# A change to a kernel

A Trainium2 kernel in raw Bass. Each change is traced through the code before it is run; then its result is given, and at the end why.

## The inputs

From the reference program:

~~~python
D_MODEL = 1024
BATCH = 1
SEQ = 512
DEPTH = 1
GRID_W = 64
CTX_LEN = 256
N_MOD = 6
DIFF_HEADS = 4
DIFF_DH = 64
DIFF_VD = 2 * DIFF_DH
ATTN_WIDTH = DIFF_HEADS * DIFF_VD
HY_WIDTH = D_MODEL - ATTN_WIDTH
HY_ORDER = 2
HY_DIRS = 2
HY_EMB_DIM = 33
HY_BANDS = (HY_EMB_DIM - 1) // 2
HY_FILTER_ORDER = 64
HY_DECAY_TARGET = 1e-2
HY_FAST_DECAY_PCT = 0.3
HY_SLOW_DECAY_PCT = 1.5
Q_COLS = DIFF_HEADS * 2 * DIFF_DH
K_COLS = Q_COLS
V_COLS = ATTN_WIDTH
HY_COLS = (HY_ORDER + 1) * HY_WIDTH
IN_COLS = Q_COLS + K_COLS + V_COLS + HY_COLS
MIX_WIDTH = ATTN_WIDTH + HY_WIDTH
D_FF = 2816
SHORT_CONV = 3
ROPE_BASE = 10000.0
QBLOCK = 128
EPS = 1e-6
F32 = jnp.float32
MEM_LEN = 256
MIX_WIDTH_2 = D_MODEL
HGRN_WIDTH = MIX_WIDTH_2 // 2
MLSTM_WIDTH = MIX_WIDTH_2 - HGRN_WIDTH
HGRN_HEADS = 4
HGRN_HEAD_DIM = HGRN_WIDTH // HGRN_HEADS
MLSTM_HEADS = 4
MLSTM_HEAD_DIM = MLSTM_WIDTH // MLSTM_HEADS
CONV_WIDTH = 5
XATTN_HEADS = 4
XATTN_HEAD_DIM = D_MODEL // XATTN_HEADS
CHUNK = 64
def setup_inputs(seed=0):
    out = dict(first_inputs(seed))
    for name, value in second_inputs(seed + 1).items():
        if name != "x":
            out[name + "_2"] = value
    return out
def setup_inputs(seed=0):
    import zlib
    import numpy as np
    out = dict(_drawn_inputs(seed))
    spreads = {}
    factors = {'norm_mix': 8.0,
     'norm_ffn': 8.0,
     'lam_q1': 8.0,
     'lam_k1': 8.0,
     'lam_q2': 3.715,
     'lam_k2': 24.747,
     'subln': 8.0,
     'hy_conv_b': 8.0,
     'hy_freq': 8.0,
     'hy_norm': 8.0,
     'ffn_conv_b': 8.0,
     'norm_xattn_2': 8.0,
     'norm_mem_2': 7.825,
     'hgrn_norm_2': 2.779,
     'mlstm_conv_b_2': 8.0,
     'mlstm_norm_2': 3.15,
     'norm_mlp_2': 6.518}
    for name, (base, spread) in spreads.items():
        noise = np.random.default_rng([zlib.crc32(name.encode()), seed]).standard_normal(out[name].shape)
        drawn = base * np.exp(spread * noise) if base else spread * noise
        out[name] = __import__('jax').numpy.asarray(drawn.astype(out[name].dtype))
    for name, factor in factors.items():
        out[name] = (out[name] * factor).astype(out[name].dtype)
    return out
~~~

## The kernel

This version passes the check below. Parts that the changes do not touch are left out, as marked.

~~~python
import math
from contextlib import ExitStack
import concourse.bass as bass
from concourse import mybir
import numpy as np
F32 = mybir.dt.float32
I32 = mybir.dt.int32
ALU = mybir.AluOpType
ACT = mybir.ActivationFunctionType
AX = mybir.AxisListType.X
P = 128
D = 1024
L = 512
CTX = 256
MEM = 256
KD = D // P
NT = L // P
HEADS = 4
# ... lines 19 to 22 left out
HC = HW // P
# ... lines 24 to 46 left out
CONSTS = [("ident", 128), ("swap", 128), ("neg_t", 4)]
CCOL = {}
NCON = 0
for _n, _w in CONSTS:
# ... lines 51 to 56 stand in the diff
STEP_MOD = {13: 8, 15: 9, 16: 10}
O_STEPS = {6: 0, 10: 1, 14: 2}
NORM_O_STEPS = {7: 0, 11: 1, 15: 2}
# ... lines 60 to 79 left out
def job_plan():
# ... lines 81 to 84 left out
    for n, (o, c, m) in enumerate(SPECTRA):
        j += [f"KE{c}_{o}_{m}"]
        if n == 1:
            j += ["mods_1"]
        j += [f"KO{c}_{o}_{m}"]
        if n == 1:
# ... lines 91 to 98 stand in the diff
            j += [f"s_{n // NT}_{n % NT}_{m}_{e}" for m in (1, 0) for e in range(2)]
        if n in O_STEPS and n < HEADS * NT:
            j += [f"o_{O_STEPS[n]}"]
        if 2 <= n < HEADS * NT + 2:
            j += [f"wt_{(n - 2) // NT}_{(n - 2) % NT}_{e}" for e in range(2)]
        if n in HY_STEPS:
            j += [f"hy_{HY_STEPS[n]}"]
# ... lines 106 to 221 left out
def operand_plan():
    rest = [(n, k) for n in ("hx1", "hc", "mix", "ffn", "xg", "hx", "mix2", "mem", "xa", "ao", "mlp") for k in range(KD)]
    return {k: i for i, k in enumerate(rest)}
def norm_plan():
    n = [("norm_x", KD), ("norm_ctx", KD)]
    n += [(f"norm_o_{h}", 1) for h in range(HEADS)]
    n += [("norm_hy", HC)]
    n += [("norm_ffn", KD), ("norm_mix2", KD), ("norm_mid", KD)]
    n += [(f"norm_ho_{h}", 1) for h in range(HEADS)]
    n += [("norm_mem", KD), ("norm_xa", KD), ("norm_mlp", KD), ("norm_fin", KD)]
    out, at = {}, 0
    for name, k in n:
# ... lines 234 to 239 stand in the diff
    f32 = np.float32
    taps = np.concatenate([np.arange(0, L, 2), np.arange(1, L, 2)])
    half = 2 * np.arange(L // 2) + 1
    odd = np.concatenate([half, 2 * L - half])
    arg = turns(taps, half, 2 * L)
# ... lines 245 to 254 stand in the diff
    slabs, slab_list = slab_plan()
    norms = norm_plan()
# ... lines 257 to 261 left out
    with ExitStack() as ctx:
        def sb(name, shape, dt=F32):
            return ctx.enter_context(nc.sbuf_tensor(name, shape, dt))
        sems = {}
        def sem(name):
            if name not in sems:
                sems[name] = ctx.enter_context(nc.semaphore(name))
            return sems[name]
# ... lines 270 to 278 left out
        ones = sb("ones", [P, P])
# ... lines 280 to 293 left out
        neg_taps = sb("neg_taps", [P, NT])
# ... lines 295 to 297 left out
        PS = [ctx.enter_context(nc.psum_tensor(f"bank{b}", [P, 512], F32)) for b in range(8)]
        def word_of(a):
            return 512 * a + (GAP if a >= GAP_AT else 0)
        def tiles(a, n):
            return arena[:, word_of(a):word_of(a) + 512 * n].rearrange("p (a b) -> p a b", b=512)
        def parts(name, a, n):
            return nc.alloc_sbuf_tensor_at(name, [P, n, 512], R32, offset=arena_at + 4 * word_of(a))[:]
        def tile(a):
            return arena[:, word_of(a):word_of(a) + 512]
        def words(a, n):
            return arena[:, word_of(a):word_of(a) + n]
# ... lines 309 to 311 left out
        def cc(name):
            a, b = CCOL[name]
# ... lines 314 to 321 stand in the diff
        Kim = [tiles(20 + 9 * o, 4) for o in range(2)]
        u = tiles(34, 12)
        Psum_f = [tiles(34, 4), tiles(42, 4)]
        Diff_f = [tiles(38, 4), tiles(52, 4)]
        raw = tiles(34, 4)
# ... lines 327 to 329 left out
        w4 = words(46, 2048)
        kall = words(46, HEADS * KEYS).rearrange("p (m t) -> p m t", m=HEADS)
        qT = tiles(52, 4)
        hc = words(52, KD * CTX).rearrange("p (k t) -> p k t", k=KD)
        delta = words(56, 2048)
        vall = tiles(56, 6)
        kc_rows = tiles(60, 2)
        posT, w123 = tile(60), tile(61)
# ... lines 338 to 344 stand in the diff
        sin_u, sin_n = tile(70), tile(71)
        hT = [tile(72), tile(73), tile(74)]
# ... lines 347 to 350 left out
        cos, sin = tile(82), tile(83)
        wT = [tiles(66, 3), tiles(80, 3)]
        abuf = [words(8 + 3 * i, 2 * KEYS).rearrange("p (m t) -> p m t", m=2) for i in range(2)]
# ... lines 354 to 389 left out
        xg_lo = [parts("xg_lo_26", 26, 6)[:, k, :] for k in range(6)] + [parts("xg_lo_14", 14, 2)[:, k, :] for k in range(2)]
# ... lines 391 to 397 left out
        def mD(h, c):
            return mD_b[h % 2] if c == "b" else [tile(24 + n) for n in range(NT)]
# ... lines 400 to 406 stand in the diff
        mix2_lo, mix2_hi = parts("mix2_lo", 50, 8), parts("mix2_hi", 42, 8)
        memT, hm, kmem = (words(a, KD * MEM).rearrange("p (k t) -> p k t", k=KD) for a in (16, 20, 28))
        hm_lo, hm_hi = (parts(n, a, 4).rearrange("p a c -> p (a c)").rearrange("p (k t) -> p k t", k=KD)
                        for n, a in (("hm_lo", 20), ("hm_hi", 24)))
        vmem = words(32, 2 * D).rearrange("p (t e) -> p t e", t=2)
        qx = tiles(36, 8)
        xk_rows = words(58, 2 * D).rearrange("p (t e) -> p t e", t=2)
        pT = tiles(44, 2)
        pbuf = [tile(46), tile(47)]
        ao_lo, ao_hi = parts("ao_lo", 24, 8), parts("ao_hi", 16, 8)
# ... lines 417 to 422 left out
        sq_ready, sq_used, sq_added = sem("sq_ready"), sem("sq_used"), sem("sq_added")
        rstd_ready, normed = sem("rstd_ready"), sem("normed")
        def full(eng, name):
            eng.wait_ge(psum_full, jobs[name] + 1)
            return PS[jobs[name] % 8]
        def done(eng, name):
            eng.wait_ge(psum_full, jobs[name] + 1)
        def free(ins, name):
            ins.then_inc(psum_free[jobs[name] % 8], 1)
        def evicted(eng, name):
            eng.wait_ge(psum_free[jobs[name] % 8], jobs[name] // 8 + 1)
        def conditions(s):
            return 2 if s < 4 else 1
        def loaded(eng, name, parts_=1):
            eng.wait_ge(sem("ld_" + name), 16 * parts_)
        w_hi, w_lo = sem("w_hi"), sem("w_lo")
# ... lines 439 to 463 left out
        norm_acc = {"norm_ctx": 51, "norm_hy": 60, "norm_ffn": 80, "norm_mid": 80, "norm_mix2": 81, "norm_mem": 83, "norm_xa": 83, "norm_mlp": 83, "norm_fin": 83}
        norm_names = list(norms)
        sq_list = []
        for name, (first, n) in norms.items():
            if name == "norm_mid":
                sq_list += [(pair, k, n) for k in range(n) for pair in ("norm_mid", "norm_mix2")]
# ... lines 470 to 479 stand in the diff
            return [(hp, lev) for hp in range(2) for lev in [0] + LEVELS + [256, 512]]
        def far_buffers(lev):
# ... lines 482 to 492 left out
        def _(sp):
            def load(dst, src, name):
                sp.dma_start(dst, src).then_inc(sem("ld_" + name), 16)
# ... lines 496 to 510 left out
            def put(s, dst, src):
                h = dst.shape[1] // 2
                for a, b in ((0, h), (h, dst.shape[1])):
                    sp.dma_start(dst[:, a:b], src[:, a:b]).then_inc(w_landed[s % 2], 16)
            def slab(kind, n, w, c0):
                s = slabs[kind, n][0]
                if slab_list[s - 2][:2] in LOW_TILES:
                    sp.wait_ge(w_lo, 2 * split_no[slab_list[s - 2][:2]] + 2)
                elif (kind, n) == ("mod", 2):
                    sp.wait_ge(sem("mod_read"), 1)
# ... lines 521 to 533 left out
            load(tiles(82, 2), io["rope"].rearrange("(a p) t -> p a t", p=P), "rope")
# ... lines 535 to 539 left out
            for m in range(HC):
                done(sp, f"hy_{HC + m}")
                sp.dma_start(ring_columns("hy", 2, m)[0], rows(io["w_in"], 2560 + P * m, P)).then_inc(sem(f"ld_hy_columns{m}"), 16)
# ... lines 543 to 552 stand in the diff
            up_v = io["ffn_w_up"].rearrange("(k p) (a c) -> p k a c", p=P, a=2)
            def up_slab(s, n):
                k = k8(s).rearrange("p k (a c) -> p k a c", a=2)
                for a in range(2):
                    src = up_v[:, :, a, 256 * n:256 * n + 256] if isinstance(n, int) else up_v[:, :, a, bass.ds(256 * n, 256)]
                    sp.dma_start(k[:, :, a, :], src).then_inc(w_landed[s % 2], 16)
# ... lines 559 to 564 left out
            for half in range(2):
# ... lines 566 to 570 left out
                with sp.Fori(0, count // 2 - 1) as i:
                    for n in range(2, 4):
                        sp.wait_ge(psum_full, j0 + 4 * (n - 1) + 8 * i)
# ... lines 574 to 582 left out
            sp.wait_ge(normed, sum(norms["norm_mid"]))
            sp.dma_start(x_rest, x).then_inc(sem("x_away"), 16)
            for n in range(3, RING + 1):
                slab("in2", n, io["w_in_2"], 512 * COLUMNS[PROJECTIONS[n - 3]])
            for n in range(RING + 1, 9):
                c0 = 512 * COLUMNS[PROJECTIONS[n - 3]]
                for m in range(HC):
                    done(sp, f"{PROJECTIONS[n - 4]}_{m}")
                    sp.dma_start(ring_columns("in2", n, m)[0], rows(io["w_in_2"], c0 + P * m, P)).then_inc(sem(f"ld_columns{m}"), 16)
            sp.wait_ge(sem("gate_a"), 2)
            sp.dma_start(gate_rows, m_R[0:64, :]).then_inc(sem("gate_rows"), 16)
            done(sp, "ho_3")
            sp.wait_ge(sem("gate_rows"), 16)
            for h in range(1, HEADS):
                for d in range(2):
                    sp.dma_start(br_rows[h - 1][d], gate_rows[32 * d + h].partition_broadcast(P)).then_inc(sem(f"ld_br{h}{d}"), 16)
# ... lines 599 to 601 left out
            sp.wait_ge(sem("x_away"), 16)
# ... lines 603 to 616 left out
            with sp.Fori(0, MQ) as q:
                for n in range(4):
                    sp.wait_ge(psum_full, j0 + 4 * (n - 1) + 16 * q)
# ... lines 620 to 622 left out
            for k in range(KD):
                sp.wait_ge(normed, first + k + 1)
                sp.dma_start(out_dram[P * k:P * k + P, :], hx[:, k, :]).then_inc(sem("stored"), 16)
            sp.wait_ge(sem("stored"), 16 * KD)
        @block.tensor
        def _(pe):
# ... lines 629 to 635 left out
            def begin(name):
                assert jobs[name] == nxt[0], (name, jobs[name], nxt[0])
                return open_bank(name)
            def end(ins):
                ins.then_inc(psum_full, 1)
                nxt[0] += 1
            def landed(kind, n):
                s = slabs[kind, n][0]
                pe.wait_ge(w_landed[s % 2], landings(s))
                return W[:, s % 2, :].rearrange("p (k c) -> p k c", k=KD)
# ... lines 646 to 651 stand in the diff
                    i = sq_at[name, n - 1]
                    pe.wait_ge(sq_ready, i + 1)
                    end(mm(ps[:, 0:width], ones[:], sq[i % 2][:, 0:width], start=False, stop=True))
                    return
                for k in range(n):
                    i = sq_at[name, k]
                    pe.wait_ge(sq_ready, i + 1)
                    ins = mm(ps[:, 0:width], ones[:], sq[i % 2][:, 0:width], start=k == 0, stop=k == n - 1)
# ... lines 660 to 713 left out
            def first_products(kind, op, x2, width=L, middle=None, at=KD, lows=0):
                w = split_slab(kind, 0)
                hi, lo = (lambda k, m, w_=w_: w_[:, k, P * m:P * m + P] for w_ in w)
                together([open_bank(f"{kind}_{m}") for m in range(4)], hi, lo, x2,
                         lambda k: pe.wait_ge(x_hi, operand_no[op, k] + 1), lambda k: operand(op, k), end, middle, at, width, lows)
# ... lines 719 to 802 left out
            for n, (o, c, m) in enumerate(SPECTRA):
                pe.wait_ge(sem("filter_ready"), NT * (o + 1))
                src = (Psum_f if c == "re" else Diff_f)[o]
                f0 = (256 if c == "im" else 0) + P * m
# ... lines 807 to 827 left out
            def context_keys():
                for t in range(2):
                    evicted(pe, f"kct_{t}")
                for n in range(2):
                    ps = begin(f"kc_{n}")
                    for i in range(4):
# ... lines 834 to 856 stand in the diff
                    operand(op, k)
                    ins = mm3(ps[:], hi[:, k, a:a + P], lo[:, k, a:a + P], w[0][:, k, :], w[1][:, k, :], k == 0, k == KD - 1)
# ... lines 859 to 861 left out
            for m in range(2):
                split_product(f"hy_{m}", w_hy0, m, "hx1", (hx1_hi, hx1_lo))
# ... lines 864 to 914 left out
            for o in range(2):
# ... lines 916 to 918 left out
                for c in range(HC):
                    pe.wait_ge(sem("fold_done"), 2 * (HC * o + c + 1))
                    for t, ps in enumerate(banks):
# ... lines 922 to 925 left out
                if o == 0:
                    head_output(HEADS - 1)
# ... lines 928 to 941 stand in the diff
                loaded(pe, "idft")
                for c in range(HC):
# ... lines 944 to 961 left out
            def up_jobs(half, u_, i, first=False):
# ... lines 963 to 966 left out
                if u_ == 0:
# ... lines 968 to 971 left out
                    together([PS[n % 8] for n in js], hi, lo, (xn_hi, xn_lo), lambda k: pe.wait_ge(x_hi, operand_no["ffn", k] + 1),
# ... lines 973 to 1280 left out
            def mlp_part(first, q):
                for n in range(4):
# ... lines 1283 to 1286 left out
                    if n == 0:
# ... lines 1288 to 1290 left out
                        together([PS[j % 8] for j in js], hi, lo, (mlp_hi, xn_lo), lambda k: pe.wait_ge(x_hi, operand_no["mlp", k] + 1),
# ... lines 1292 to 1310 left out
        def _(act):
            A = nc.scalar.activation
            def copy(out, name, src):
                full(act, name)
                free(A(out, src, ACT.Copy), name)
            def log_exp_tables():
                act.preload_act_table_set("natural_log_exp_and_others")
            def split_w(kind, n, halves=(0, 1)):
                s = slabs[kind, n][0]
                act.wait_ge(w_landed[s % 2], landings(s))
                if s >= 2 and slab_list[s - 2][:2] in LOW_TILES:
                    done(act, slab_list[s - 2][2])
                for i in halves:
                    s_, a, b = slab_halves(kind, n)[i]
                    A(high_half(kind, n, i), W[:, s_, a:b], ACT.Copy).then_inc(w_hi, 1)
            def split_columns(n, m):
# ... lines 1327 to 1333 left out
                A(hi, w, ACT.Copy).then_inc(sem("columns_hi"), 1)
# ... lines 1335 to 1337 left out
            def square_tile(name, k, src, width=L, scale=None):
                i = sq_at[name, k]
                if i >= 2:
# ... lines 1341 to 1343 left out
                    elif pname not in norm_acc:
                        act.wait_ge(sq_used, sq_count[i - 2])
                    elif pk:
                        act.wait_ge(sq_added, sq_count[i - 2])
                dst = tile(norm_acc[name]) if name in norm_acc and k == 0 else sq[i % 2]
                A(dst[:, 0:width], src, ACT.Square, **({} if scale is None else {"scale": scale})).then_inc(sq_ready, 1)
# ... lines 1350 to 1357 left out
            def norm_factor(name, width=L, features=D):
# ... lines 1359 to 1364 left out
                A(rstd[:, 0:width], rstd[:, 0:width], ACT.Exp, scale=-0.5).then_inc(rstd_ready, 1)
# ... lines 1366 to 1374 left out
            A(silu[:, :, 6:8], pc("cc", 0, 16).rearrange("p (k c) -> p k c", c=2), ACT.Silu).then_inc(sem("silu_ready"), 1)
# ... lines 1376 to 1388 left out
            def decays(o):
                for i in range(8 * o, 8 * o + 8):
# ... lines 1391 to 1400 left out
                    A(dec[i % 2], delta[:, 512 * (2 * o + d):512 * (2 * o + d) + 512], ACT.Exp,
                      scale=neg_taps[:, t:t + 1]).then_inc(sem("dec_ready"), 1)
# ... lines 1403 to 1411 left out
            def high_inputs(tiles_):
                for k in tiles_:
                    act.wait_ge(normed, norms["norm_x"][0] + k + 1)
# ... lines 1415 to 1424 left out
            for k in range(KD):
                act.wait_ge(normed, norms["norm_ctx"][0] + k + 1)
# ... lines 1427 to 1473 left out
            def output_copied(h):
                if h:
                    act.wait_ge(normed, norms[f"norm_o_{h - 1}"][0] + 1)
# ... lines 1477 to 1480 left out
            def split_hyena(n, m):
# ... lines 1482 to 1488 left out
                A(hi, w, ACT.Copy).then_inc(sem("hy_columns_hi"), 1)
# ... lines 1490 to 1505 left out
            for o in range(2):
                if o:
                    mod_rows_out(11)
# ... lines 1509 to 1515 stand in the diff
                    for h in range(HEADS):
                        act.wait_ge(normed, sum(norms[f"norm_o_{h}"]))
# ... lines 1518 to 1520 left out
            norm_stat("norm_hy", lambda k: u[:, k, :], features=HW, before=lambda k: act.wait_ge(sem("z_done"), HC + k + 1))
            first, n = norms["norm_hy"]
# ... lines 1523 to 1535 left out
            def gelu_tiles(half, i, u_, following):
# ... lines 1537 to 1539 left out
                if following is None:
                    s = slabs["up", n0][0] + u_ + 1
                    act.wait_ge(w_landed[s % 2], landings(s) + 32 * i)
                    for a_, b_ in ((0, 2048), (2048, 4096)):
                        A(W_hi[:, s % 2, a_:b_], W[:, s % 2, a_:b_], ACT.Copy).then_inc(w_hi, 1)
                elif following:
                    split_w(*following)
                for n in (2 * u_, 2 * u_ + 1):
# ... lines 1548 to 1556 left out
                    A(f, PS[ja % 8][:], ACT.Identity, scale=w("ffn_conv_w", FK), bias=w("ffn_conv_b", 0)).then_inc(sem("ff_mid"), 1)
                    act.wait_ge(psum_free[ja % 8], ja // 8 + 1 + i)
                    A(f, f, ACT.Gelu).then_inc(sem("ff_gelu"), 1)
                for n in (2 * u_, 2 * u_ + 1):
# ... lines 1561 to 1564 left out
                    A(o, ffa[n % 4], ACT.Copy).then_inc(sem("ff_hi"), 1)
            for half in range(2):
# ... lines 1567 to 1572 left out
                if half:
                    act.wait_ge(sem("ld_wgate"), 64)
                    done(act, "down_7")
                    A(wgate_hi, wgate, ACT.Copy).then_inc(sem("wgate_hi"), 1)
# ... lines 1577 to 1582 left out
            for k in range(KD):
# ... lines 1584 to 1586 left out
                square_tile("norm_mid", k, x[:, k, :])
                square_tile("norm_mix2", k, x[:, k, :], scale=pc("final_norm", k))
                if k == 0:
                    act.wait_ge(sem("gain_mix2"), 1)
                A(xg_hi[:, k, :], x[:, k, :], ACT.Copy, scale=gain_mix2[:, k:k + 1]).then_inc(x_hi, 1)
# ... lines 1592 to 1602 left out
            for k in range(KD):
                act.wait_ge(normed, norms["norm_mix2"][0] + k + 1)
# ... lines 1605 to 1640 left out
            def far_out(h):
# ... lines 1642 to 1647 left out
                A(s[:, :, 128:256], pv[:, 0], ACT.Copy).then_inc(sem("far256"), 1)
# ... lines 1649 to 1719 left out
            def forget_logs():
                act.wait_ge(sem("far_decay_B"), 2)
                A(m_e[0:64, :], zg[64:128, :], ACT.Abs).then_inc(sem("g_act"), 1)
                A(m_ig[0:64, :], zg[0:64, :], ACT.Copy).then_inc(sem("g_act"), 1)
                A(m_lf[0:64, :], zg[64:128, :], ACT.Copy).then_inc(sem("g_act"), 1)
# ... lines 1725 to 1780 left out
            A(acol[:, 256:512], acol[:, 0:256], ACT.Copy, scale=-1.0).then_inc(sem("acol_minus"), 1)
# ... lines 1782 to 1842 left out
            for h in range(HEADS):
# ... lines 1844 to 1853 left out
                    decay(h + 2, 0, "f")
                elif h + 2 == HEADS:
                    split_w("out2", 0, (0,))
# ... lines 1857 to 1864 stand in the diff
            for k in range(n):
                act.wait_ge(normed, first + k + 1)
                split_x(hm_hi[:, k, :], hm[:, k, :])
            split_w("xk", 0)
            norm_squares("norm_xa", lambda k: xb[:, k, :], before=lambda k: evicted(act, f"out2_{k}"))
            for n in range(2):
                split_w(*(("xk", 1) if n == 0 else ("xv", 0)))
                if n:
                    norm_factor("norm_xa")
# ... lines 1874 to 1918 left out
            def high_mlp(k):
                A(mlp_hi[:, k, :], xb[:, k, :], ACT.Copy, scale=pc("norm_mlp_2", k)).then_inc(x_hi, 1)
# ... lines 1921 to 1931 left out
            def mlp_part(q, last):
                for n in range(4):
                    if not (last and n == 3):
                        s = s0 + n + 1
                        act.wait_ge(w_landed[s % 2], landings(s) + 64 * q)
                        for a, b in ((0, 2048), (2048, 4096)):
                            A(W_hi[:, s % 2, a:b], W[:, s % 2, a:b], ACT.Copy).then_inc(w_hi, 1)
# ... lines 1939 to 1948 left out
        def _(dve):
            V = nc.vector
            links = [0]
            def link(ins):
                links[0] += 1
                ins.then_inc(sem("dve_step"), 1)
                dve.wait_ge(sem("dve_step"), links[0])
            def rstd_is(name):
                dve.wait_ge(rstd_ready, [n_ for n_ in norms if n_ not in ("norm_mix2", "norm_mid")].index(name) + 1)
            def normalise(name, src, gain, dst, width=L, before=None):
                first, n = norms[name]
                rstd_is(name)
                for k in range(n):
                    if before:
                        before(k)
                    V.scalar_tensor_tensor(dst(k), src(k), gain(k), rstd[:, 0:width], ALU.mult, ALU.mult).then_inc(normed, 1)
            def split_w(kind, n, halves=(0, 1)):
                no = split_no[kind, n]
                for i in halves:
                    s, a, b = slab_halves(kind, n)[i]
                    dve.wait_ge(w_hi, 2 * no + i + 1)
                    V.tensor_tensor(low(kind, n)[:, a:b], W[:, s, a:b], high_half(kind, n, i).bitcast(F32), ALU.subtract).then_inc(w_lo, 1)
            def split_columns(n, m):
                dve.wait_ge(sem("columns_hi"), HC * (n - RING) + m + 1)
                w, hi, lo = ring_columns("in2", n, m)
                V.tensor_tensor(lo, w, hi.bitcast(F32), ALU.subtract).then_inc(sem("columns_lo"), 1)
# ... lines 1975 to 2048 left out
            for o in range(2):
                for i, t in enumerate(T_ORDER):
                    f_, b_ = f"h4_{o}_{t}_0", f"h4_{o}_{t}_1"
# ... lines 2052 to 2059 left out
                    V.tensor_tensor(hb, ps[:], dec[1], ALU.mult).then_inc(psum_free[jobs[b_] % 8], 1)
# ... lines 2061 to 2095 left out
            link(V.tensor_tensor(lam[:, 3:4], lam[:, 1:2], lam[:, 0:1], ALU.subtract))
            link(V.tensor_scalar(lam[:, 2:3], lam[:, 3:4], -LAM_INIT, None, ALU.add))
            link(V.tensor_scalar(subln[:], pc("subln"), 1.0 - LAM_INIT, None, ALU.mult))
            loaded(dve, "rope")
            split_w("q", 0)
            def rope(c, dst, n):
                for m in range(HEADS):
                    evicted(dve, f"{c}_{m}")
                    a_, b_ = rot_a[m % 2], rot_b[m % 2]
# ... lines 2105 to 2114 stand in the diff
            mod_products(5, range(KD))
            split_w("v", 0)
            mod_column(4)
# ... lines 2118 to 2163 left out
            for n in range(HEADS * NT):
# ... lines 2165 to 2171 left out
                for columns_ in HY_SPLITS.get(n, ()):
                    dve.wait_ge(sem("hy_columns_hi"), HC * (columns_[0] - 1) + columns_[1] + 1)
                    w, hi, lo = ring_columns("hy", *columns_)
                    V.tensor_tensor(lo, w, hi.bitcast(F32), ALU.subtract).then_inc(sem("hy_columns_lo"), 1)
# ... lines 2176 to 2184 left out
            def fold(o, c):
# ... lines 2186 to 2190 left out
                V.tensor_tensor(folded[:, c, 1, :], z[:, 0:256], z[:, 511:255:-1], ALU.subtract).then_inc(sem("fold_done"), 1)
            done(dve, f"wt_{HEADS - 1}_{NT - 1}_1")
            for c in range(HC):
                fold(0, c)
            mod_column(10)
# ... lines 2196 to 2201 stand in the diff
                    if m >= 2:
                        dve.wait_ge(sem("y_added"), 2 * (HC - 1) * o + 2 * (m - 2) + 2)
                    zr = full(dve, re)
                    V.tensor_tensor(Y[:, m, :], zr[:], Kre[o][:, m, :], ALU.mult).then_inc(sem("spec"), 1)
                    free(V.tensor_tensor(Y[:, 4 + m, :], zr[:], Kim[o][:, m, :], ALU.mult), re)
                    zi = full(dve, im)
                    V.tensor_tensor(ta, zi[:], Kim[o][:, m, :], ALU.mult).then_inc(sem("spec"), 1)
                    free(V.tensor_tensor(tb, zi[:], Kre[o][:, m, :], ALU.mult), im)
# ... lines 2210 to 2213 left out
                    if m == HC - 1:
                        dve.wait_ge(sem("spec"), 2 * (HC * o + m + 1))
                        V.tensor_tensor(Y[:, m, :], Y[:, m, :], ta, ALU.subtract).then_inc(sem("y_last"), 1)
# ... lines 2217 to 2254 left out
            def gate_tiles(half, i, u_, following):
# ... lines 2256 to 2258 left out
                if following is None:
                    s, no = slabs["up", n0][0] + u_ + 1, split_no["up", n0] + u_ + 1
                    for e, (a_, b_) in enumerate(((0, 2048), (2048, 4096))):
                        dve.wait_ge(w_hi, 2 * no + e + 1 + 4 * i)
                        V.tensor_tensor(W_lo[:, s % 2, a_:b_], W[:, s % 2, a_:b_], W_hi[:, s % 2, a_:b_].bitcast(F32),
                                        ALU.subtract).then_inc(w_lo, 1)
                else:
                    split_w(*following)
                for n in (2 * u_, 2 * u_ + 1):
# ... lines 2268 to 2274 left out
                    V.scalar_tensor_tensor(f[:, 1:L], PS[ja % 8][:, 0:L - 1], w(0), f[:, 1:L], ALU.mult, ALU.add).then_inc(sem("ff_tap"), 1)
                    dve.wait_ge(sem("ff_tap"), t0 + n + 1 + 4 * i)
                    V.scalar_tensor_tensor(f[:, 0:L - 1], PS[ja % 8][:, 1:L], w(2 * FK), f[:, 0:L - 1], ALU.mult, ALU.add).then_inc(psum_free[ja % 8], 1)
                    dve.wait_ge(psum_full, jb + 1 + 8 * i)
                    dve.wait_ge(sem("ff_gelu"), t0 + n + 1 + 4 * i)
                    V.tensor_tensor(f, f, PS[jb % 8][:], ALU.mult).then_inc(psum_free[jb % 8], 1)
                for n in (2 * u_, 2 * u_ + 1):
# ... lines 2282 to 2285 left out
                    V.tensor_tensor(lo, f, hi.bitcast(F32), ALU.subtract).then_inc(sem("ff_lo"), 1)
            def gained_low(k):
                dve.wait_ge(x_hi, operand_no["xg", k] + 1)
                V.scalar_tensor_tensor(xg_lo[k], x[:, k, :], gain_mix2[:, k:k + 1], xg_hi[:, k, :].bitcast(F32),
                                       ALU.mult, ALU.subtract).then_inc(x_lo, 1)
            def half_out(kind, half, gain, after):
                for m in range(KD):
# ... lines 2293 to 2302 left out
                    if half and m == 1:
                        dve.wait_ge(sem("wgate_hi"), 1)
                        V.tensor_tensor(wgate_lo, wgate, wgate_hi.bitcast(F32), ALU.subtract).then_inc(sem("wgate_lo"), 1)
# ... lines 2306 to 2327 left out
            free(V.tensor_tensor(r_mix, r_mix, r_mid, ALU.mult), "norm_mix2")
            dve.wait_ge(normed, sum(norms["norm_ffn"]))
# ... lines 2330 to 2339 left out
            dve.wait_ge(normed, sum(norms["norm_mix2"]))
# ... lines 2341 to 2389 left out
            def exponents(hp, lev):
# ... lines 2391 to 2398 left out
                V.tensor_tensor(Ar, Gr, ref(Gc, 1, hp, lev), ALU.subtract).then_inc(sem("EA_ready"), 1)
                V.tensor_tensor(Bl, ref(Gc, 1, hp, lev), Gl, ALU.subtract)
                V.tensor_tensor(Br, Fr, ref(Fc, 0, hp, lev), ALU.subtract).then_inc(sem("EB_ready"), 1)
# ... lines 2402 to 2456 left out
            def head_gated(h):
                dve.wait_ge(normed, sum(norms[f"norm_ho_{h}"]))
# ... lines 2459 to 2527 left out
            V.tensor_tensor(m_a[0:64, :], m_ig[0:64, :], m_F[0:64, :], ALU.subtract).then_inc(sem("gate_a"), 1)
# ... lines 2529 to 2594 left out
            for h in range(HEADS):
# ... lines 2596 to 2602 left out
                if h + 1 == HEADS:
                    split_w("out2", 0, (1,))
# ... lines 2605 to 2610 left out
                    for k in range(HC):
                        split_x("mix2", k, mix2_lo[:, k, :], mix2[:, k, :], mix2_hi[:, k, :])
# ... lines 2613 to 2618 stand in the diff
                for m in tiles_:
                    ps = full(dve, f"{kind}_{m}")
# ... lines 2621 to 2627 stand in the diff
                split_x("mem", k, hm_lo[:, k, :], hm[:, k, :], hm_hi[:, k, :])
            split_w("xk", 0)
            residual("out2", [5, 6, 7])
# ... lines 2631 to 2635 left out
            normalise("norm_xa", lambda k: xb[:, k, :], lambda k: pc("norm_xattn_2", k), lambda k: xq_in[:, k, :])
# ... lines 2637 to 2672 left out
            def low_mlp(ks):
                for k in ks:
                    evicted(dve, f"out3_{k}")
                    dve.wait_ge(x_hi, operand_no["mlp", k] + 1)
                    V.scalar_tensor_tensor(xn_lo[:, k, :], xb[:, k, :], pc("norm_mlp_2", k), mlp_hi[:, k, :].bitcast(F32),
                                           ALU.mult, ALU.subtract).then_inc(x_lo, 1)
# ... lines 2679 to 2691 left out
            def mlp_part(q, last):
                for n in range(4):
# ... lines 2694 to 2696 left out
                    if not (last and n == 3):
                        s = s0 + n + 1
                        for e, (a, b) in enumerate(((0, 2048), (2048, 4096))):
                            dve.wait_ge(w_hi, 2 * (w0 + n + 1) + e + 1 + 8 * q)
                            V.tensor_tensor(W_lo[:, s % 2, a:b], W[:, s % 2, a:b], W_hi[:, s % 2, a:b].bitcast(F32),
                                            ALU.subtract).then_inc(w_lo, 1)
                    if n < 2:
                        for m in range(4 * n, 4 * n + 4):
                            j = j0 + m
                            dve.wait_ge(psum_full, j + 1 + 16 * q)
                            V.scalar_tensor_tensor(relu[m % 4], PS[j % 8][:], 0.0, rstd[:], ALU.max, ALU.mult).then_inc(psum_free[j % 8], 1)
# ... lines 2708 to 2711 left out
                            V.tensor_tensor(sq_lo[:, m, :], rsq[m % 2], sq_hi[:, m, :].bitcast(F32), ALU.subtract).then_inc(sem("sq_lo"), 1)
# ... lines 2713 to 2715 left out
            def part_out(q, m):
                j = j0 + MH + m
                dve.wait_ge(psum_full, j + 1 + 16 * q)
                V.tensor_tensor(xb[:, m, :], PS[j % 8][:], xb[:, m, :], ALU.add).then_inc(psum_free[j % 8], 1)
# ... lines 2720 to 2726 left out
        def _(pool):
            G = nc.gpsimd
            G.memset(eps[:], EPS)
            G.memset(ones[:], 1.0).then_inc(sem("ones_ready"), 1)
            def load(dst, src, name):
                pool.dma_start(dst, src).then_inc(sem("ld_" + name), 16)
            def add_square(name, k, width=L):
                i = sq_at[name, k]
                acc = tile(norm_acc[name])[:, 0:width]
                pool.wait_ge(sq_ready, i + 1)
                if k > 1:
# ... lines 2738 to 2744 stand in the diff
            for i in range(KD * len(SUMMED_MODS)):
                s, k = divmod(i, KD)
                s += SUMMED_MODS[0]
# ... lines 2748 to 2753 stand in the diff
                    pool.wait_ge(sem("spec"), 2 * (HC * o + m + 1))
                    G.tensor_tensor(Y[:, m, :], Y[:, m, :], ta, ALU.subtract).then_inc(sem("y_added"), 1)
# ... lines 2756 to 2760 left out
            def split_half(kind, n, e):
                s, a, b = slab_halves(kind, n)[e]
                pool.wait_ge(w_hi, 2 * split_no[kind, n] + e + 1)
                G.tensor_tensor(W_lo[:, s, a:b], W[:, s, a:b], W_hi[:, s, a:b].bitcast(F32), ALU.subtract).then_inc(w_lo, 1)
# ... lines 2765 to 2767 left out
            load(x, io["xT"].rearrange("(k p) t -> p k t", p=P), "x2")
            add_squares("norm_hy")
# ... lines 2770 to 2773 left out
            pool.wait_ge(sem("wgate_zero"), 1)
            for g in range(4):
# ... lines 2776 to 2782 stand in the diff
            load(masks_f, io["masks"].rearrange("p (n t) -> p n t", t=P), "masks")
            done(pool, "fb_3")
            load(tiles(82, 2), io["bias_rows"].partition_broadcast(P).rearrange("p (a t) -> p a t", a=2), "bias_rows")
            done(pool, "ho_3")
            load(tri, io["tri"].rearrange("p (d t) -> p d t", d=2), "tri")
            loaded(pool, "tri")
            for h in range(HEADS):
                for d in range(2):
                    for n, j in enumerate(range(NT) if d == 0 else range(NT - 1, -1, -1)):
# ... lines 2792 to 2809 left out
def shape_constants():
# ... lines 2811 to 2815 left out
    swap = np.zeros((P, P), f32)
    swap[partner, p] = 1
# ... lines 2818 to 2820 left out
    times = np.linspace(0.0, 1.0, L, dtype=f32)
# ... lines 2822 to 2847 left out
    idft = np.concatenate([ire, iim]).astype(f32)
# ... lines 2849 to 2856 left out
        lo, hi = PCOL[name]
# ... lines 2858 to 2867 left out
    lo = PCOL["gate_b"][0]
# ... lines 2869 to 2890 left out
~~~

## The check

Each version is built for the chip and then run in the instruction-level simulator with its race detector on. The run must end, and the outputs must be finite and agree with the reference within bounds. A version can fail by a data race, a semaphore race, a deadlock, NaN or inf, wrong values, a read of memory that it has not written, or a refusal by the build. The simulator fills memory that was never written with NaN and refuses most reads of bytes that still belong to an earlier tile.

## Change 1, to the kernel above

~~~diff
--- before.py
+++ after.py
@@ -51,6 +51,7 @@
     CCOL[_n] = (NCON, NCON + _w)
     NCON += _w
 V_ORDER = list(range(FFT))
+ROPE_PARTNER = [(p + 16) % 32 for p in range(32)]
 HY_STEPS = {0: 2, 1: 3, 2: 4, 3: 5, 4: 6, 5: 7, 7: 8, 8: 9, 9: 10, 11: 11}
 HY_SPLITS = {0: [(1, 0), (1, 1)], 1: [(1, 2)], 2: [(1, 3)], 4: [(2, 0)], 5: [(2, 1)], 6: [(2, 2)], 8: [(2, 3)]}
 COLUMN_SLABS = [("hy", 2), ("mod", 8), ("in2", 7), ("in2", 8)]
@@ -91,8 +92,8 @@
             j += ["modc_0"]
     j += ["norm_ctx"]
     j += [f"k_{m}" for m in range(HEADS)] + [f"kct_{t}" for t in range(2)]
-    j += ["q_0"] + [f"kc_{n}" for n in range(2)] + [f"krot_{m}" for m in range(HEADS)] + ["q_1", "modc_4", "q_2", "q_3", "modc_5"]
-    j += [f"v_{t}" for t in V_ORDER[:2]] + [f"qrot_{m}" for m in range(HEADS)] + [f"v_{t}" for t in V_ORDER[2:]]
+    j += ["q_0"] + [f"kc_{n}" for n in range(2)] + ["q_1", "modc_4", "q_2", "q_3", "modc_5"]
+    j += [f"v_{t}" for t in V_ORDER]
     j += ["modc_6", "hy_0", "hy_1", "modc_7"]
     for n in range(HEADS * NT + 2):
         if n < HEADS * NT:
@@ -234,6 +235,10 @@
         out[name] = (at, k)
         at += 0 if name == "norm_mlp" else k
     return out
+def high_part(v):
+    bits = np.ascontiguousarray(v, np.float32).view(np.uint32).astype(np.uint64)
+    bits = (bits + 0x7FF + ((bits >> 12) & 1)) & 0xFFFFF000
+    return bits.astype(np.uint32).view(np.float32)
 def transform_tables():
     def turns(a, b, parts):
         return math.pi * (np.outer(a, b) % (2 * parts)) / parts
@@ -245,10 +250,11 @@
     dft_k = np.concatenate([np.cos(arg), -np.sin(arg)], axis=1).astype(f32)
     arg = turns(2 * np.arange(L // 2) - (L - 1), odd, 4 * L)
     dft_z = np.concatenate([np.cos(arg), -np.sin(arg)], axis=1).astype(f32)
+    dft_z_hi = high_part(dft_z)
     arg = turns(odd, half, 4 * L)
     idft = (np.concatenate([np.cos(arg), -np.sin(arg)]) / L).astype(f32)
     times = np.linspace(0.0, 1.0, L, dtype=f32)[taps]
-    return {"dft_k": dft_k, "dft_z": dft_z, "idft_y": idft, "neg_taps": np.ascontiguousarray(-times.reshape(NT, P).T)}
+    return {"dft_k": dft_k, "dft_z": dft_z_hi, "dft_z_lo": dft_z - dft_z_hi, "idft_y": idft, "neg_taps": np.ascontiguousarray(-times.reshape(NT, P).T)}
 def two_blocks(nc, io, out_dram):
     tables = {n: nc.inline_tensor(v, name="table_" + n).ap() for n, v in transform_tables().items()}
     jobs = job_plan()
@@ -314,8 +320,7 @@
             return con[:, a:b]
         ident = cc("ident")
         Kdft = tiles(62, 4)
-        Zdft = words(4, 2 * 1024).rearrange("p (t f) -> p t f", t=2)
-        Bdft = words(8, 8 * 256).rearrange("p (f t) -> p f t", f=8)
+        Bdft = words(56, 8 * 256).rearrange("p (f t) -> p f t", f=8)
         folded = words(12, 4 * 512).rearrange("p (c d t) -> p c d t", c=HC, d=2)
         ctxT = words(66, KD * CTX).rearrange("p (k t) -> p k t", k=KD)
         Kre = [tiles(16 + 9 * o, 4) for o in range(2)]
@@ -338,7 +343,10 @@
         xin = tiles(0, 8)
         x_sq = tiles(16, 8)
         x_parts = tile(16)
-        zt = tiles(0, 4)
+        Zdft, Zdft_lo = (parts(f"dft_z_{n}", a, 4).rearrange("p a c -> p (a c)").rearrange("p (t f) -> p t f", t=2)
+                         for n, a in (("hi", 4), ("lo", 8)))
+        zt_hi = parts("zt_hi", 0, 4)
+        zt_lo = [parts(f"zt_lo_{d}", a, 2) for d, a in enumerate((54, 60))]
         mix = tiles(62, 8)
         hx1 = tiles(70, 8)
         Y = tiles(70, 8)
@@ -400,7 +408,7 @@
         m_t, m_h = tile(29), [tile(28), tile(30)]
         m_diag = [tile(18), tile(19)]
         br_rows = [[tile(8 + 2 * h + d) for d in range(2)] for h in range(HEADS - 1)]
-        limits = words(14, NT * 64).rearrange("p (t r) -> p t r", r=64)
+        limits = words(22, NT * 64).rearrange("p (t r) -> p t r", r=64)
         TILE_PAIRS = (((0, 1), (2, 3)), ((3, 2), (1, 0)))
         S2 = [tiles(32, 4), tiles(36, 4)]
         tri = words(40, 2 * P).rearrange("p (d t) -> p d t", d=2)
@@ -470,10 +478,11 @@
             elif name not in ("norm_x", "norm_mix2"):
                 sq_list += [(name, k, n) for k in range(n)]
         sq_at = {(name, k): i for i, (name, k, n) in enumerate(sq_list)}
+        ONE_SUM = ("norm_hy", "norm_mid", "norm_mix2", "norm_mem", "norm_xa", "norm_mlp")
         sq_count, c_ = [], {True: 0, False: 0}
         for name, k, n in sq_list:
             pooled = name in norm_acc
-            if (0 if pooled else -1) < k < n - 1:
+            if (0 if pooled else -1) < k < n - 1 + (name in ONE_SUM):
                 c_[pooled] += 1
             sq_count.append(c_[pooled])
         def hgrn_steps():
@@ -543,10 +552,10 @@
             for m in range(HC):
                 done(sp, f"hy_{2 * HC + m}")
                 sp.dma_start(ring_columns("mod", 8, m)[0], rows(io["w_mod"], 4096 + P * m, P)).then_inc(sem("ld_mod_columns"), 16)
-            load(Zdft, tables["dft_z"].rearrange("(t p) f -> p t f", p=P), "dft_z")
             for n in range(9, 12):
                 slab("mod", n, io["w_mod"], 512 * n)
             done(sp, f"wt_{HEADS - 1}_{NT - 1}_1")
+            done(sp, f"o_{HEADS - 1}")
             load(Bdft, tables["idft_y"].rearrange("(f p) t -> p f t", p=P), "idft")
             for n in range(2):
                 slab("out", n, io["w_out"], 512 * n)
@@ -646,6 +655,10 @@
             def norm_sum(name, width=L):
                 first, n = norms[name]
                 ps = begin(name)
+                if name in ONE_SUM:
+                    pe.wait_ge(sq_added, sq_count[sq_at[name, n - 1]])
+                    end(mm(ps[:, 0:width], ones[:], tile(norm_acc[name])[:, 0:width], start=True, stop=True))
+                    return
                 if name in norm_acc:
                     pe.wait_ge(sq_added, sq_count[sq_at[name, n - 2]])
                     mm(ps[:, 0:width], ones[:], tile(norm_acc[name])[:, 0:width], start=True, stop=False)
@@ -834,23 +847,15 @@
                         m, t = 2 * n + i // 2, i % 2
                         ins = nc.tensor.transpose(ps[:, P * i:P * i + P], kc_rows[:, t, P * m:P * m + P], ident)
                     end(ins)
-            def rotate(c):
-                for m in range(HEADS):
-                    evicted(pe, f"{c}_{m}")
-                    ps = begin(f"{c}rot_{m}")
-                    end(mm(ps[:], cc("swap"), raw[:, m, :], start=True, stop=True))
             w = split_slab("q", 0)
             for m in range(HEADS):
                 split_product(f"q_{m}", w, m, "hx1", (hx1_hi, hx1_lo))
                 if m == 0:
                     context_keys()
-                    rotate("k")
                 elif m % 2:
                     modulation_columns(4 + m // 2)
             w = split_slab("v", 0)
-            for n, t in enumerate(V_ORDER):
-                if n == 2:
-                    rotate("q")
+            for t in V_ORDER:
                 ps = begin(f"v_{t}")
                 op, hi, lo, a = ("hc", hc_hi, hc_lo, P * t) if t < 2 else ("hx1", hx1_hi, hx1_lo, P * (t - 2))
                 for k in range(KD):
@@ -928,14 +933,18 @@
                 else:
                     modulation_columns(11)
                 loaded(pe, "dft_z")
+                loaded(pe, "dft_z_lo")
                 for m in range(HC):
                     for d, c in enumerate(("Zre", "Zim")):
+                        ps = begin(f"{c}_{o}_{m}")
+                        f = slice(512 * d + P * m, 512 * d + P * m + P)
+                        for t in range(2):
+                            pe.wait_ge(sem("zt_hi"), NT * o + 2 * d + t + 1)
+                            for n, table in enumerate((Zdft, Zdft_lo)):
+                                mm(ps[:], table[:, t, f], zt_hi[:, 2 * d + t, :], start=t + n == 0, stop=False)
                         for t in range(2):
                             evicted(pe, f"zt_{o}_{2 * d + t}")
-                        ps = begin(f"{c}_{o}_{m}")
-                        f0 = 512 * d + P * m
-                        for t in range(2):
-                            ins = mm(ps[:], Zdft[:, t, f0:f0 + P], zt[:, 2 * d + t, :], start=t == 0, stop=t == 1)
+                            ins = mm(ps[:], Zdft[:, t, f], zt_lo[d][:, t, :], start=False, stop=t == 1)
                         end(ins)
                     if (o, m) == (0, 0):
                         norm_sum(f"norm_o_{HEADS - 1}")
@@ -1509,7 +1518,7 @@
                 for t in range(NT):
                     if o:
                         done(act, "Zim_0_3")
-                    copy(zt[:, t, :], f"zt_{o}_{t}", PS[jobs[f"zt_{o}_{t}"] % 8][:])
+                    A(zt_hi[:, t, :], full(act, f"zt_{o}_{t}")[:], ACT.Copy).then_inc(sem("zt_hi"), 1)
                 if o == 0:
                     output_copied(HEADS - 1)
                     output_norm(HEADS - 1)
@@ -1857,8 +1866,8 @@
                 head_factor(h)
                 if h + 2 == HEADS:
                     split_w("out2", 0, (1,))
+            split_w("out2", 1)
             lstm_high(HEADS - 1)
-            split_w("out2", 1)
             loaded(act, "mem")
             norm_stat("norm_mem", lambda k: memT[:, k, :], MEM)
             first, n = norms["norm_mem"]
@@ -2105,10 +2114,9 @@
                     if m >= 2:
                         dve.wait_ge(sem("rope_done"), n + m - 1)
                     V.tensor_tensor(a_, raw[:, m, :], cos, ALU.mult).then_inc(sem("rope_a"), 1)
-                    ps = full(dve, f"{c}rot_{m}")
-                    free(V.tensor_tensor(b_, ps[:], sin, ALU.mult), f"{c}rot_{m}")
+                    link(V.stream_shuffle(b_, raw[:, m, :], ROPE_PARTNER))
+                    link(V.tensor_tensor(b_, b_, sin, ALU.mult))
                     dve.wait_ge(sem("rope_a"), n + m + 1)
-                    evicted(dve, f"{c}rot_{m}")
                     V.tensor_tensor(dst(m), a_, b_, ALU.add).then_inc(sem("rope_done"), 1)
             mod_products(4, range(KD))
             rope("k", lambda m: kall[:, m, CTX:KEYS], 0)
@@ -2196,6 +2204,12 @@
             for o in range(2):
                 if o:
                     done(dve, "y_0_3")
+                for t in range(NT):
+                    ps = full(dve, f"zt_{o}_{t}")
+                    if o == 0 and t == 2:
+                        done(dve, f"o_{HEADS - 1}")
+                    dve.wait_ge(sem("zt_hi"), NT * o + t + 1)
+                    free(V.tensor_tensor(zt_lo[t // 2][:, t % 2, :], ps[:], zt_hi[:, t, :].bitcast(F32), ALU.subtract), f"zt_{o}_{t}")
                 for m in range(HC):
                     re, im = f"Zre_{o}_{m}", f"Zim_{o}_{m}"
                     ta, tb = hyt[m % 2]
@@ -2613,6 +2627,7 @@
                 else:
                     lstm_low(h - 1)
             head_scaled(HEADS - 1)
+            split_w("out2", 1)
             lstm_out(HEADS - 1)
             lstm_low(HEADS - 1)
             def residual(kind, tiles_):
@@ -2621,7 +2636,6 @@
                     free(V.tensor_tensor(xb[:, m, :], ps[:], xb[:, m, :], ALU.add), f"{kind}_{m}")
             loaded(dve, "x_back")
             residual("out2", [0])
-            split_w("out2", 1)
             residual("out2", [1, 2, 3, 4])
             normalise("norm_mem", lambda k: memT[:, k, :], lambda k: pc("norm_mem_2", k), lambda k: hm[:, k, :], MEM)
             for k in range(KD):
@@ -2738,7 +2752,7 @@
                     pool.wait_ge(sq_added, sq_count[sq_at[name, k - 1]])
                 G.tensor_tensor(acc, acc, sq[i % 2][:, 0:width], ALU.add).then_inc(sq_added, 1)
             def add_squares(name, width=L):
-                for k in range(1, norms[name][1] - 1):
+                for k in range(1, norms[name][1] - 1 + (name in ONE_SUM)):
                     add_square(name, k, width)
             add_squares("norm_ctx", CTX)
             done(pool, "KOim_1_1")
@@ -2748,6 +2762,10 @@
                 if i >= 4:
                     pool.wait_ge(sem("mod_added"), i - 3)
                 pool.dma_start(mod_ring[i % 4], io["w_mod"][P * k:P * k + P, 512 * s:512 * s + 512]).then_inc(sem(f"ld_mod_row{i % 4}"), 16)
+            done(pool, f"hy_{3 * HC - 1}")
+            load(Zdft, tables["dft_z"].rearrange("(t p) f -> p t f", p=P), "dft_z")
+            done(pool, f"wt_{HEADS - 1}_{NT - 1}_1")
+            load(Zdft_lo, tables["dft_z_lo"].rearrange("(t p) f -> p t f", p=P), "dft_z_lo")
             def spectrum_sums(o):
                 for m in range(HC - 1):
                     ta, tb = hyt[m % 2]
@@ -2776,7 +2794,7 @@
                 with nc.allow_non_contiguous_dma("four gate columns"):
                     pool.dma_start(wgate[:, :, 32 * g:32 * g + 4], io["w_in_2"][:, 4608 + 4 * g:4612 + 4 * g].rearrange(
                         "(k p) c -> p k c", p=P)).then_inc(sem("ld_wgate"), 16)
-            for k in range(1, KD - 1):
+            for k in range(1, KD):
                 for name in ("norm_mid", "norm_mix2"):
                     add_square(name, k)
             done(pool, "ff_3")
~~~

### Trace

1. Hunks in order.
- `ROPE_PARTNER` added; eight `krot`/`qrot` jobs leave `job_plan`.
- `high_part` added; `dft_z` splits into hi and lo tables.
- `Bdft` moves from tile 8 to 56; `Zdft` becomes typed parts at 4, `Zdft_lo` at 8, `zt_hi` at 0, `zt_lo` at 54 and 60.
- `limits` moves from 14 to 22.
- `ONE_SUM` changes `sq_count`, `norm_sum`, `add_squares` and the mid/mix2 pool loop.
- SP: the `Zdft` load leaves, and `Bdft` also waits for o_3. Pool gains both `dft_z` loads.
- PE: `rotate` removed; Z products become three passes.
- ACT: zt copies become `zt_hi`; `split_w("out2", 1)` moves up.
- DVE: shuffle in rope, a `zt_lo` loop, `split_w("out2", 1)` moved up.

2. Job order. The plan is now q_0, kc_0, kc_1, q_1, modc_4, q_2, q_3, modc_5, v_0..v_5. PE issues q_0, `context_keys()`, q_1, then `modulation_columns(4 + m // 2)` with m=1 gives 4, q_2, q_3, m=3 gives 5, then `for t in V_ORDER`. These agree with the assert in `begin`. Eight jobs removed leave every later job's bank number unchanged modulo 8.

3. Can the shorter list block on a bank? Counting k_0 as 0: modc_4 is 10, modc_5 is 13, v_0 is 14. v_4 at 18 needs modc_4 freed; DVE reaches `mod_column(4)` after rope k and `split_w("v", 0)`, both fed by earlier work. hy_0 at 21 needs modc_5 freed; that point in DVE is not printed. No cycle shows.

4. Rope. `V.stream_shuffle(b_, raw[:, m, :], ROPE_PARTNER)` permutes inside 32 partitions. Does it equal `swap[partner, p] = 1`? The definition of `partner` is left out. Two 32-wide axes in a 64-wide head fit a 16-apart pair, and the map is its own inverse, so direction is immaterial. `link` waits on `dve_step` after the shuffle and after the multiply by `sin`, so the same-engine read-after-write, which the Trainium skill's VectorE page calls unsafe without a semaphore, is covered. The sum waits `rope_a >= n+m+1`. For m=2, `rot_b[0]` was last read by the add of m=0, and `rope_done >= n+1` covers it.

5. Who overwrites `raw`? q copies and later `u` at tile 34 do. Their waits are left out. `rope_done` would cover the shuffle; a wait on `rope_a` alone would not. This remains open, with no printed fault.

6. Tables. `high_part` rounds away 12 bits; `dft_z - dft_z_hi` is the remainder. Each is [256, 1024], viewed p by 2 by 1024, which is 2048 words, four tiles. The destinations are 32-bit rounded parts, so an fp32 source casts; the DMA page allows a cast only from GpSimd, and the loads are indeed on `pool`.

7. Addresses of those loads. `Zdft` 4-7 waits `hy_{3 * HC - 1}` = hy_11, the last of the waits that preceded the old load. `Zdft_lo` 8-11 lies on `abuf` (8-10, 11-13); it waits wt_3_3_1, the last transposition, the very wait `Bdft` had there. `folded` is 12-15, clear of it.

8. Could pool stall before these loads? They follow the mod ring, which waits `mod_added`. `spectrum_sums` follows in the same queue, and DVE needs its `y_added` in the first o loop, so the ring already had to drain without the later spectra except possibly its early part. Direct `mod` slabs 9..11 and columns 8 go by SP, and `mod_products(4)` and `(5)` run in the rope phase, which suggests an early end. `SUMMED_MODS` is not printed.

9. `zt_lo[0]`, 54-55, overlaps `qT` heads 2 and 3. DVE passes `done(dve, f"wt_{HEADS - 1}_{NT - 1}_1")` before the folds, after all scores. `zt_lo[1]`, 60-61, overlaps `vall` 56-61; `done(dve, o_3)` at t=2 closes it. `Bdft` 56-59 also waits o_3. Tile 60 is norm_hy's accumulator, but its first square waits `z_done >= HC+1`, after the o=1 products.

10. Does DVE's wait for o_3 lock? PE issues zt_0_0..3, then `head_output(HEADS - 1)`, then Z. The o_3 bank is that of a job eight earlier, so a held zt bank does not block it. Zre_0_0 needs `zt_hi` 1, 2 and evictions of zt_0, zt_1, which DVE gives without o_3. Zim_0_0 needs 3, 4 after o_3. No cycle.

11. PSUM. ACT reads zt_t, then increments `zt_hi`; DVE waits `NT * o + t + 1` before reading that bank, so the two never meet in one bank. The subtraction has one PSUM input, which is legal. The free moves to DVE, after ACT's read.

12. Second trip, o=1. ACT waits Zim_0_3 before overwriting `zt_hi`; DVE waits y_0_3 before `zt_lo`. PE waits `zt_hi` 5..8. The first pass has start at t+n=0 only, stop at the last lo pass: one group, hi·hi, lo·hi, hi·lo. The dropped lo·lo term is tiny.

13. Norm sums. For a `ONE_SUM` name with n=8, counts rise at k=1..7; pool now adds k=1..7, in list order for mid and mix2 too. PE waits `sq_count[... n - 1]`, then one matmul. norm_hy with n=4 has k=1..3. Reuse of the last `sq` slot rests on partly unseen lines 1341-1343. Under either visible alternative, `sq_added` at k=n-1 now exists, and a wait on the finished norm job follows pool's add. Accumulator 83 passing from norm_mem to norm_xa follows `norm_factor`, which needs the sum.

14. out2. ACT order of splits stays out2 0, out2 1, xk 0, as on DVE. ACT splits before `lstm_high(3)`, DVE before `lstm_out(3)`; DVE's wait on `w_hi` is met without its own later work. Where `low("out2", 1)` lies is unseen. `limits` at tile 22 avoids `m_diag` 18-19, `br_rows` 8-13 and `mD` 24-27; `hm` 20-23 is written only after residuals 0 to 4 of out2. Other residents of 22, and of 14, are left out.

15. Weighing. No printed line gives a fault. The riskiest new access is `zt_lo[1]` over `vall`, closed by `done(dve, f"o_{HEADS - 1}")` at t=2. The remainder of risk is unseen guards on `raw`, tile 22 and out2's low tiles, where a race would be the likely form. The forecast is a pass.

Verdict before the run: it passes the check (chance of passing: 77 in 100).

### Result

The version failed with a semaphore race.

~~~text
SemaphoreRace: DVE (I-12312) increments semaphore 117:w_lo from 64 to 65 and is not ordered after PE (I-5470)'s wait for it >= 64, which can be met by Pool (I-13193) (incremented it to 63) and also by this update: on hardware the wait may pass after either.
~~~

## Trying a fix

PE's I-5470 waits for `w_lo` at 64. Pool's I-13193 raised it to 63, and DVE's I-12312 raises it from 64 to 65 without being ordered after that wait. DVE's only moved split is `split_w("out2", 1)`, so the 65 is likely its first half and 64 the total for `out2` 0. DVE's printed call splits only half 1 of that slab; Pool likely splits half 0. If Pool is late, DVE's half 1 and both halves of slab 1 also reach 64, and PE may read an unwritten low half. Formerly the split's place behind `lstm_out(HEADS - 1)` and `residual("out2", [0])` put DVE after PE's wait. The repair can order DVE's next increments after both counted ones. A wait for `2 * split_no["out2", 0] + 2` does so and keeps the early split. `w_hi` has one writer here, ACT, in order.

~~~diff
--- before.py
+++ after.py
@@ -2628,4 +2628,5 @@
                     lstm_low(h - 1)
             head_scaled(HEADS - 1)
+            dve.wait_ge(w_lo, 2 * split_no["out2", 0] + 2)
             split_w("out2", 1)
             lstm_out(HEADS - 1)
~~~

The wait stands before DVE's own later increments, so only Pool's half and DVE's half can meet it, and the 65 then follows both. A deadlock would need Pool's half to depend on `lstm_out(HEADS - 1)`; the message shows 63 and 64 reached before the 65, which itself precedes that call, so the wait can be met. The remaining risk is a later fault that this one hid, in the `norm_mem`, `norm_xa` or `norm_mlp` sums or in the final values. Chance of passing: 82 in 100.

The patched version passed the check.

The pass confirms that the added wait removes the reported race; the patched version was not run on a chip. It cures the fault, keeps the early split, and gives up only DVE's freedom to run ahead of Pool's half. Pool's share and which slab 64 belongs to were guesses at left-out lines. "both halves of slab 1 also reach 64" overstates: counted from 62, half 1 and slab 1's first half suffice.

## Why change 1 failed

The rule for a wait for at least a count, where each increment adds 1 as on `w_lo`: an increment that it does not count must be ordered after the wait or after the increments that it counts. It comes from the meaning of such a wait, which cannot tell who raised the count. Before the change, the split's place behind `lstm_out(HEADS - 1)` and `residual("out2", [0])` gave the first order. On hardware PE could multiply by stale low weights; how often was not measured.

The trace in hindsight. Step 14 went wrong. It closed the move with "DVE's wait on `w_hi` is met without its own later work", which tests only for deadlock. It compared the split order on ACT and DVE and left Pool out, as if `w_lo` rose in slab order.

Three printed places should have raised the doubt. `split_w("out2", 0, (1,))` does one half only, so half 0 is split by another call, which the excerpt does not show. Pool's `split_half` increments the same `w_lo`. The removed call stood after `residual("out2", [0])`, which begins with `full(dve, f"{kind}_{m}")`: DVE waited there for PE's finished out2_0 product, and the diff takes the split out from behind that wait.

Step 15 names "out2's low tiles" as a risk, but as an unseen guard on memory and not as a count, so it does not reach the cause. Its "No printed line gives a fault" passes over the order that the printed diff removes.

To carry over. When an increment is moved earlier on a counting semaphore that more than one engine raises, find each earlier wait that does not count it, and check that the increment is still ordered after that wait or after all the increments that the wait counts; then ask which wait the old position gave for that.
